# A change to a kernel

A Trainium2 kernel in raw Bass. Each change is traced through the code before it is run; then its result is given, and at the end why.

## The inputs

From the reference program:

~~~python
D_MODEL = 1024
BATCH = 1
SEQ = 512
DEPTH = 2
MIX_WIDTH = D_MODEL
HEAD_DIM = 64
N_HEADS_DIFF = MIX_WIDTH // (4 * HEAD_DIM)
N_HEADS_FOX = MIX_WIDTH // (2 * HEAD_DIM)
DIFF_WIDTH = N_HEADS_DIFF * 2 * HEAD_DIM
FOX_WIDTH = N_HEADS_FOX * HEAD_DIM
IN_WIDTH = 3 * DIFF_WIDTH + 3 * FOX_WIDTH + N_HEADS_FOX
ROT_DIM = HEAD_DIM // 4
ROPE_THETA = 500000.0
Q_BLOCK = 128
D_FF = ((8 * D_MODEL // 3 + 255) // 256) * 256
EPS = 1e-6
NEG_INF = -1e30
DEPTH_2 = 1
SB_HEADS = 8
SB_HEAD_DIM = 64
SB_WIDTH = SB_HEADS * SB_HEAD_DIM
HG_HEADS = 4
HG_KEY_DIM = 128
HG_VAL_DIM = 128
HG_KEY_WIDTH = HG_HEADS * HG_KEY_DIM
HG_WIDTH = HG_HEADS * HG_VAL_DIM
HG_CHUNK = 64
MIX_WIDTH_2 = SB_WIDTH + HG_WIDTH
FFN_HIDDEN = -(-8 * D_MODEL // (3 * 256)) * 256
IN_SIZES = (SB_WIDTH, SB_WIDTH, SB_WIDTH, HG_KEY_WIDTH, HG_KEY_WIDTH,
            HG_WIDTH, HG_WIDTH, D_MODEL, D_MODEL)
IN_WIDTH_2 = sum(IN_SIZES)
_drawn_inputs = setup_inputs
def setup_inputs(seed=0):
    out = dict(first_inputs(seed))
    for name, value in second_inputs(seed + 1).items():
        if name != "x":
            out[name + "_2"] = value
    return out
def setup_inputs(seed=0):
    import zlib
    import numpy as np
    out = dict(_drawn_inputs(seed))
    spreads = {}
    factors = {'norm1_g_2': 8.0,
     'q_norm_g_2': 26.425,
     'k_norm_g_2': 27.515,
     'lb_table_2': 8.0,
     'hg_norm_g_2': 8.0,
     'norm2_g_2': 7.617}
    for name, (base, spread) in spreads.items():
        noise = np.random.default_rng([zlib.crc32(name.encode()), seed]).standard_normal(out[name].shape)
        drawn = base * np.exp(spread * noise) if base else spread * noise
        out[name] = __import__('jax').numpy.asarray(drawn.astype(out[name].dtype))
    for name, factor in factors.items():
        out[name] = (out[name] * factor).astype(out[name].dtype)
    return out
~~~

## The kernel

This version passes the check below. Parts that the changes do not touch are left out, as marked.

~~~python
import math
from contextlib import ExitStack
import numpy as np
import concourse.bass as bass
from concourse import mybir
F32 = mybir.dt.float32
F32R = mybir.dt.float32r
BF16 = mybir.dt.bfloat16
I32 = mybir.dt.int32
ALU = mybir.AluOpType
ACT = mybir.ActivationFunctionType
AX = mybir.AxisListType
P = 128
# ... lines 14 to 18 left out
CW = 512
F = 2816
KF = F // P
HD = 64
# ... lines 23 to 32 left out
JOIN, TURN, PRODUCT, OUTPUT = 2, 5, 7, 8
# ... lines 34 to 93 left out
SIDE = [[] for _ in range(SLOTS)]
STEPS_AT = [[0] * 8 for _ in range(SLOTS)]
def spread(units, first, last):
    total = sum(STEPS_OF[kind] for kind, u in units)
# ... lines 98 to 118 left out
def build(nc, x, positions, attn_pre_g, w_in, forget_bias, lam_q1, lam_k1, lam_q2, lam_k2, diff_sub_g,
# ... lines 120 to 123 left out
    with ctx:
        def sb(name, shape, dt=F32, scope=ctx):
            return scope.enter_context(nc.sbuf_tensor(name, shape, dt))
        def sem(name):
            return ctx.enter_context(nc.semaphore(name))
        X = sb("X", [P, T, D])
        w_hi = sb("w_hi", [P, R, 2, CW], F32R)
        ring = ExitStack()
        raw = sb("raw", [P, R, 2, CW], F32, ring)
        ring.close()
        w_lo = sb("w_lo", [P, R, 2, CW], F32R)
# ... lines 135 to 155 left out
        rsum = sb("rsum", [P, 4])
        dsum = sb("dsum", [P, 8, 2])
        drec = sb("drec", [P, 8, 2])
# ... lines 159 to 191 left out
        XN = at2(0, T, D)
        raw_far = at2(24576, R, 2, CW)
        gain_rows = at2(20000, 1, P)[0:KD, 0, :]
        const_rows = at2(20128, 1, P)[:, 0, :]
        raw_mid = at2(15872, R, 2, CW)
        QA = at2(0, T, CW)
        KA = at2(2048, T, CW)
        MIX = XN
        VA = at2(4096, T, CW)
        QB = at2(6160, T, CW)
        KB = at2(8208, T, CW)
# ... lines 203 to 208 left out
        SQ = at2(21168, T, CW)
# ... lines 210 to 221 left out
        VS = at2(8192, T, CW)
        QS, KS = at2(10240, T, CW), at2(12288, T, CW)
        SQ2 = at2(15872, T, CW)
# ... lines 225 to 228 left out
        VAL, GG = at2(19968, T, CW), at2(22016, T, CW)
        GATE_SB = at2(24064, T, D)
        NE = LEVELS + 2
        LOGF = at2r(4096, T, CW)
        logf_lo = (view(GR, 0, (T, P)), view(GR, T * P, (T, P)), at2r(12672, T, P), at2r(28160, T, P))
        q_sig, logf_t, g_sig = at2(6144, 4, SEQ), at2(8448, 4, SEQ), at2(10496, T, CW)
# ... lines 235 to 241 left out
        GATE_HG = (at2(13824, T, CW), at2(6144, T, CW))
        pos_i = at2(12000, T).bitcast(I32)
        ang = at2(12016, 8, T, ROT)
        freq = at2(12304, ROT)
        fw_raw = at2(12320, DEPTH, KD, 8)
        causal_f = at2(12448, P)
        sums_f = at2(15000, LEVELS + 4, P)
        pairs_f = at2(12576, LEVELS + 1, P)
        lam_in = at2(13600, DEPTH * 4, HD)
        lam_s = at2(14112, 8)
        lam_t = at2(14120, DEPTH * 2, HD)
        PS = ctx.enter_context(nc.psum_tensor("PS", [P, 8, 512], F32))
        x_in = [sem(f"x_in{t}") for t in range(T)]
        const_in = sem("const_in")
        gain_in = sem("gain_in")
        raw_in = [sem(f"raw_in{r}") for r in range(R)]
        up_in = [sem(f"up_in{r}") for r in range(R)]
        hi_ready, lo_ready, w_used = sem("hi_ready"), sem("lo_ready"), sem("w_used")
        evac = [sem("evac0"), sem("evac1")]
        xn_ready, ts_mm, ts_hi, ts_lo = sem("xn_ready"), sem("ts_mm"), sem("ts_hi"), sem("ts_lo")
        x_ready, sq_done, ss_ready, y0_ready = sem("x_ready"), sem("sq_done"), sem("ss_ready"), sem("y0_ready")
        yg_done, tile_done, half_sq, base_ready = (
            sem(n) for n in ("yg_done", "tile_done", "half_sq", "base_ready"))
        silu_done, h_mul, h_hi, h_lo = sem("silu_done"), sem("h_mul"), sem("h_hi"), sem("h_lo")
        trig_done, lam_dots, lam_exps = sem("trig_done"), sem("lam_dots"), sem("lam_exps")
        fw_done, first_in, gain_mm, gain_done = sem("fw_done"), sem("first_in"), sem("gain_mm"), sem("gain_done")
        rows_in, rows_mm, rows_done = sem("rows_in"), sem("rows_mm"), sem("rows_done")
        dve_step, act_step, pool_step = sem("dve_step"), sem("act_step"), sem("pool_step")
        qk2_done = sem("qk2_done")
        f_mm, f_copied, f_turned, f_biased, f_log, f_gate, c_mm, c_placed = (sem(n) for n in ("f_mm", "f_copied", "f_turned", "f_biased", "f_log", "f_gate", "c_mm", "c_placed"))
        c_turned, c_copied, pair_rows_done = sem("c_turned"), sem("c_copied"), sem("pair_rows_done")
        tr_mm, tr_act, tr_dve = sem("tr_mm"), sem("tr_act"), sem("tr_dve")
        s_mm, max_done, exp_done, pt_mm, pt_ev, o_mm, o_norm = (
            sem(n) for n in ("s_mm", "max_done", "exp_done", "pt_mm", "pt_ev", "o_mm", "o_norm"))
        out_done = sem("out_done")
        lb_max, lb_exp = sem("lb_max"), sem("lb_exp")
        sig_done, qk_copied, qk_sq, log_done, f_sum, key_done = (sem(n) for n in ("sig_done", "qk_copied", "qk_sq", "log_done", "f_sum", "key_done"))
        oh_sq, hg_rstd = sem("oh_sq"), sem("hg_rstd")
        z_mm, l_done, sp_done, rest_mm, arg_done, w_exp, w_mask, av_mm, av_ev = (
            sem(n) for n in ("z_mm", "l_done", "sp_done", "rest_mm", "arg_done", "w_exp", "w_mask", "av_mm", "av_ev"))
        e_mm, e_exp, after_mm, after_exp, qe_done, ke_done, a_mm, a_sum, ket_mm, ket_ev, kv_mm, state_done, oh_mm, oh_ev = (
            sem(n) for n in ("e_mm", "e_exp", "after_mm", "after_exp", "qe_done", "ke_done", "a_mm", "a_sum", "ket_mm",
                             "ket_ev", "kv_mm", "state_done", "oh_mm", "oh_ev"))
        in2_tile, in2_ev, lf_mm, lf_act, lf_dve, gate_sig = (
            sem(n) for n in ("in2_tile", "in2_ev", "lf_mm", "lf_act", "lf_dve", "gate_sig"))
        gate_tile = sem("gate_tile")
        a_read, joined, diff_sq, diff_rstd = sem("a_read"), sem("joined"), sem("diff_sq"), sem("diff_rstd")
        y_sb_done, final_ready = sem("y_sb_done"), sem("final_ready")
        const_total = []
        BY_HALF = {"ffn0": 1, "in1": 2, "ffn1": 3, "in2": 4, "ffn2": 5}
        TS_OF = {"in0": 0, "out0": 1, "ffn0": 2, "in1": 3, "out1": 4, "ffn1": 5, "in2": 6, "branch2": 7, "out2": 8, "ffn2": 9}
        TS0, _n = {}, 0
        for _stage in TS_OF:
            TS0[_stage] = _n
            _n += 2 * KD if _stage == "in0" or _stage in BY_HALF or _stage == "out2" else KD
        weights = {}
        for l in range(DEPTH):
            weights[f"in{l}"] = w_in[l]
            weights[f"out{l}"] = w_out[l]
            weights[f"ffn{l}"] = (w_gate[l], w_up[l])
            weights[f"down{l}"] = w_down[l]
        weights["in2"] = w_in_2[0]
        weights["branch2"] = w_branch_2[0]
        weights["out2"] = w_out_2[0]
        weights["ffn2"] = (w_ffn_gate_2[0], w_ffn_up_2[0])
# ... lines 307 to 318 left out
            return turn_bank(stage) + (2 if half == 1 and k < 4 else 0) + k % 4 // 2
        def is_ffn(stage):
            return stage.startswith("ffn")
        TILED = ["out0", "down0", "out1", "down1", "out2", "down2"]
        def wait_tile(engine, stage, t):
            if t < T - 1:
                engine.wait_ge(tile_done, (T - 1) * TILED.index(stage) + t + 1)
            else:
                engine.wait_ge(w_used, 4 * (LAP0[stage] + LAPS[stage]))
        DIFF_SUMS, DIFF_ROOT = 43, 49
        def lap_subs(stage, lap3):
            return DOWN_SUBS[4 * lap3:4 * lap3 + 4] if is_down(stage) else [2] * 4
        items1 = []
        for h in range(4):
            cols = slice(h * P, (h + 1) * P)
            items1 += [(QA[:, :, cols], P, QAT[:, h, :], HD ** -0.5), (KA[:, :, cols], P, KAT[:, h, :], 1.0)]
        for h in range(4):
            cols = slice(h * P, (h + 1) * P)
            items1 += [(QB[:, :, cols], P, QBT[:, h, :], HD ** -0.5), (KB[:, :, cols], P, KBT[:, h, :], 1.0)]
        items2 = []
        for h in range(4):
            cols = slice(h * P, (h + 1) * P)
            items2 += [(QS[:, :, cols], P, [q[:, h, :] for q in QST], one_head[:, :]), (KS[:, :, cols], P, KST[:, h, :], qkg[:, 1:2])]
        units1 = [("diff", (h, m), i) for h in range(4) for i in range(T) for m in range(2)]
        units1 += [("fox", (2 * pair + m, m), i) for pair in range(4) for i in range(T) for m in range(2)]
        has_output = [not (kind == "diff" and m == 0) for kind, (h, m), i in units1]
        def outputs(u):
            return sum(has_output[:u + 1])
        def joins(u):
            return sum(1 for kind, (h, m), i in units1[:u + 1] if kind == "diff" and m == 1)
        n_out, n_join = outputs(len(units1) - 1), joins(len(units1) - 1)
        units2 = [(h, j) for h in range(8) for j in reversed(range(T))]
        sp_at = {3: 0, 2: 128, 1: 384, 0: 768}
        hg_units = [(i, h) for i in range(T) for h in range(4)]
        psum_e = PS[:, 4:6, :].rearrange("p b (l t) -> p (b l) t", t=P)
        psum_a = PS[:, 6, :].rearrange("p (l t) -> p l t", t=P)
        dtot = small[:, 4, 28:32]
        n_states = 4 * (T - 1)
        def states_before(u):
            return min(u, n_states)
        def in2_slot(j):
            return (LAP0["in2"] + WOVEN[0] + j // 4, j % 4) if j < 4 * len(WOVEN) else (LAP0["branch2"], j - 4 * len(WOVEN))
        def wait_in2(engine, c, t):
            if t < T - 1:
                engine.wait_ge(in2_tile, (T - 1) * (c - WOVEN[0]) + t + 1)
            else:
                engine.wait_ge(w_used, 4 * (LAP0["in2"] + c) + 4)
        block = ctx.enter_context(nc.Block())
        @block.sync
        def _(sp):
            def load_x(ts):
                for t in ts:
                    sp.dma_start(X[:, t, :], x[0, t * P:(t + 1) * P, :]).then_inc(x_in[t], 16)
            def load_lap(stage, lap, chunk, lap3, slots=range(R)):
                row = P * sum(sum(lap_subs(stage, before)) for before in range(lap3))
                for r, subs in enumerate(lap_subs(stage, lap3)):
                    rows = slice(row, row + subs * P)
                    row += subs * P
                    if r not in slots:
                        continue
                    dst = raw_of(stage, lap)
                    if dst is raw:
                        sp.wait_ge(w_used, 4 * (lap - 1) + r + 1)
                    elif stage == "branch2":
                        sp.wait_ge(a_mm, 2 * len(hg_units))
                        sp.wait_ge(hi_ready, 4 * (lap - 1) + r + 1)
                    elif stage == "ffn2" and isinstance(chunk, int):
                        sp.wait_ge(ts_mm, TS0["out2"] + 2 * KD)
                        sp.wait_ge(hi_ready, 4 * (lap - 1) + r + 1)
                    elif lap is not None:
                        sp.wait_ge(lo_ready, 4 * (lap - 1) + r + 1)
                    if is_ffn(stage):
                        gate, up = weights[stage]
                        half = CW // 2
# ... lines 393 to 395 left out
                        sp.dma_start(dst[:, r, :, half:CW],
                                     up[rows, bass.ds(chunk * half, half)].rearrange("(k p) n -> p k n", p=P)
                                     ).then_inc(up_in[r], 16)
                    else:
                        sp.dma_start(dst[:, r, 0:subs, :],
                                     weights[stage][rows, bass.ds(chunk * CW, CW)].rearrange("(k p) n -> p k n", p=P)
# ... lines 402 to 412 left out
            for v in (q_norm_g_2[0], k_norm_g_2[0]):
                for n in range(2):
                    sp.dma_start(const_rows[row:row + 1, HD * n:HD * n + HD], v.unsqueeze(0)).then_inc(rows_in, 16)
# ... lines 416 to 449 left out
            sp.dma_start(out[0, :, 0:CW].rearrange("(t p) n -> p t n", p=P), X[:, :, 0:CW]).then_inc(out_done, 16)
            for t in range(T):
                sp.wait_ge(final_ready, t + 2)
                sp.dma_start(out[0, t * P:(t + 1) * P, CW:D], X[:, t, CW:D]).then_inc(out_done, 16)
            sp.wait_ge(out_done, 16 * (T + 1))
        @block.gpsimd
        def _(pool):
            def lo_slot(lap, r):
                pool.wait_ge(hi_ready, 4 * lap + r + 1)
                for n in range(LO_PIECES):
                    cols = slice(n % 2 * (CW // 2), n % 2 * (CW // 2) + CW // 2)
                    last = nc.gpsimd.tensor_tensor(w_lo[:, r, n // 2, cols], raw[:, r, n // 2, cols],
                                                   w_hi[:, r, n // 2, cols].bitcast(F32), ALU.subtract)
                last.then_inc(lo_ready, 1)
            def lo_lap(stage, lap, lap3):
                for r, subs in enumerate(lap_subs(stage, lap3)):
                    if stage in BY_HALF and isinstance(lap, int):
                        seen = 4 * (BY_HALF[stage] - 1)
                        if r == 0:
                            pool.wait_ge(x_ready, seen + 2)
                        elif r == 1:
                            pool.wait_ge(xn_ready, T * TS_OF[stage] + 2)
                        elif r == 3:
                            pool.wait_ge(x_ready, seen + 4)
                    pool.wait_ge(hi_ready, 4 * lap + r + 1)
                    nc.gpsimd.tensor_tensor(w_lo[:, r, 0:subs, :], raw_of(stage, lap)[:, r, 0:subs, :],
                                            w_hi[:, r, 0:subs, :].bitcast(F32), ALU.subtract).then_inc(lo_ready, 1)
            pool.wait_ge(xn_ready, 2)
            for stage, laps in STAGES:
                if is_down(stage):
                    with pool.Fori(0, 2) as chunk:
                        for lap3 in range(3):
                            lo_lap(stage, LAP0[stage] + chunk * 3 + lap3, lap3)
                elif stage in ("out0", "out1"):
                    l = int(stage[-1])
                    lo_lap(stage, LAP0[stage], 0)
                    mixed = MIX[:, :, 0:CW]
                    pool.wait_ge(o_norm, n_out * l + n_join)
                    nc.gpsimd.tensor_tensor(SQ, mixed, mixed, ALU.mult).then_inc(diff_sq, 1)
                    pool.wait_ge(diff_rstd, l + 1)
                    for t in range(T):
                        row = MIX[:, t, 0:CW].rearrange("p (h d) -> p h d", h=4)
                        nc.gpsimd.tensor_tensor(row, row, small[:, 5, 4 * t:4 * t + 4].unsqueeze(2).to_broadcast([P, 4, P]),
                                                ALU.mult).then_inc(xn_ready, 1)
                    lo_lap(stage, LAP0[stage] + 1, 0)
                elif stage == "in2":
                    for lap in range(WOVEN[0]):
                        lo_lap(stage, LAP0[stage] + lap, 0)
                    for j in range(3):
                        lo_slot(*in2_slot(j))
                    for m, side in enumerate(SIDE):
                        for kind, u in side:
                            if kind == "sb" and u >= 3 and u - 3 < len(units2):
                                v = u - 3
                                pool.wait_ge(w_exp, v + 1)
                                diag = sb_l[v % 6][:, 0:P]
                                nc.gpsimd.tensor_tensor(diag, diag, SUMS[:, BEFORE, :], ALU.mult).then_inc(w_mask, 1)
                            if kind == "hg" and u < len(hg_units):
                                i, h = hg_units[u]
                                pool.wait_ge(e_exp, u + 1)
                                n = LEVELS
                                if i < T - 1:
                                    pool.wait_ge(after_exp, u + 1)
                                    n = LEVELS + 1
                                if u >= 2:
                                    pool.wait_ge(a_mm, 2 * (u - 1))
                                    pool.wait_ge(ket_mm, states_before(u - 1))
                                nc.gpsimd.tensor_tensor(
                                    hg_k[u % 2][:, 0:n, :], hg_e[u % 2][:, 1:n + 1, :],
# ... lines 519 to 522 left out
                elif stage == "branch2":
                    lo_lap(stage, LAP0[stage] + 1, 0)
                elif stage == "out2":
# ... lines 526 to 534 left out
        def _(act):
            steps = [0]
            roots = [0]
            def link(ins):
                steps[0] += 1
                ins.then_inc(act_step, 1)
                act.wait_ge(act_step, steps[0])
            def hi_lap(stage, lap, lap3=0, ffn_lap=None, slots=range(R)):
                for r in slots:
# ... lines 544 to 549 left out
                    nc.scalar.activation(w_hi[:, r, 0:subs, :], raw_of(stage, lap)[:, r, 0:subs, :], ACT.Copy).then_inc(hi_ready, 1)
            def hi_first(stage, slots=range(R)):
                hi_lap(stage, LAP0[stage], 0, FFN_SEEN.get(stage), slots)
            def transposed_hi(stage, late=R, ks=range(KD)):
                ts = TS_OF[stage]
                for k in ks:
# ... lines 556 to 558 left out
                    nc.scalar.activation(xt_hi[:, k, :], PS[:, turn_bank(stage) + k % 4, :], ACT.Copy,
                                         scale=gcol[:, ts, k:k + 1]).then_inc(ts_hi, 1)
            def half_hi(stage, half, ks):
                ts = TS_OF[stage]
                for k in ks:
                    act.wait_ge(ts_mm, TS0[stage] + KD * half + (k | 1) + 1)
                    nc.scalar.activation(xt_hi[:, k, 256 * half:256 * half + 256],
                                         PS[:, half_bank(stage, half, k), k % 2 * 256:k % 2 * 256 + 256], ACT.Copy,
                                         scale=gcol[:, ts, k:k + 1]).then_inc(ts_hi, 1)
            def first_root(n, count):
                link(nc.scalar.activation(small[:, 3, 0:n], small[:, 0, 0:n], ACT.Ln, scale=1.0 / count, bias=EPS))
                roots[0] += 1
                nc.scalar.activation(small[:, 1, 0:n], small[:, 3, 0:n], ACT.Exp, scale=-0.5).then_inc(y0_ready, 1)
            def norm_tile(n, t):
# ... lines 573 to 579 left out
                link(nc.scalar.activation(small[:, 3, t:t + 1], small[:, 0, t:t + 1], ACT.Ln, scale=1.0 / D, bias=EPS))
                nc.scalar.activation(small[:, 1, t:t + 1], small[:, 3, t:t + 1], ACT.Exp, scale=-0.5).then_inc(y0_ready, 1)
                roots[0] += 1
            def post_tile(stage, n_post, t, junk):
# ... lines 584 to 592 left out
                link(nc.scalar.activation(small[:, 3, t:t + 1], ssq[:, 1, t:t + 1], ACT.Ln, scale=1.0 / D,
                                          bias=vbase[:, t:t + 1]))
                nc.scalar.activation(small[:, 1, t:t + 1], small[:, 3, t:t + 1], ACT.Exp, scale=-0.5).then_inc(y0_ready, 1)
# ... lines 596 to 635 left out
            def turned_out(item, bank):
                src, rows, dst, scale = item
                if not isinstance(dst, list):
                    return nc.scalar.activation(dst, PS[0:rows, bank, :], ACT.Copy, scale=scale)
                for m in range(2):
                    last = nc.scalar.activation(dst[m], PS[:, bank, :], ACT.Copy, scale=scale[:, m:m + 1])
                return last
            def attention1(l):
# ... lines 644 to 648 left out
                nc.scalar.activation(f_rows, PS[0:16, 0, :], ACT.Copy).then_inc(f_copied, 1)
                for n, item in enumerate(items1):
                    if n == 4:
                        act.wait_ge(f_biased, l + 1)
                        link(nc.scalar.activation(fy[:, 1], fy[:, 0], ACT.Abs))
                        link(nc.scalar.activation(fy[:, 1], fy[:, 1], ACT.Exp, scale=-1.0))
                        nc.scalar.activation(fy[:, 1], fy[:, 1], ACT.Ln, bias=1.0).then_inc(f_log, 1)
                    if n % 2 == 0:
                        act.wait_ge(tr_mm, len(items1) * l + n + 1)
                        turned_out(item, 2 + n % 6).then_inc(tr_act, 1)
                b, bo, bj = len(units1) * l, n_out * l, n_join * l
                for u in range(len(units1) + TURN):
                    v = u - TURN
                    if v >= 0 and has_output[v]:
                        i = units1[v][2]
                        n = outputs(v)
                        act.wait_ge(pt_mm, bo + n)
                        if bo + n > 2:
                            act.wait_ge(o_mm, bo + n - 2)
                        nc.scalar.activation(probT[:, n % 2, 0:P * (i + 1)], PS[:, 4 + n % 2, 0:P * (i + 1)],
                                             ACT.Copy).then_inc(pt_ev, 1)
                    if u < len(units1):
                        kind, (h, m), i = units1[u]
                        act.wait_ge(max_done, b + u + 1)
                        if u >= PROBS and has_output[u - PROBS]:
                            act.wait_ge(pt_mm, bo + outputs(u - PROBS))
                        elif u >= PROBS:
                            act.wait_ge(joined, bj + joins(u - PROBS + 1))
                        elif l and u == 0:
                            act.wait_ge(pt_mm, bo)
                        if u == COLUMNS_AT:
                            act.wait_ge(c_turned, l + 1)
                            nc.scalar.activation(decayT, PS[:, COLUMNS_BANK, :], ACT.Copy).then_inc(c_copied, 1)
# ... lines 682 to 687 stand in the diff
            def product_with_post(stage, n_post, next_stage, junk):
                laps, first = LAPS[stage] // 2, first_set(stage)
                for lap in range(1, laps + 1):
                    hi_lap(stage, LAP0[stage] + lap, lap % laps)
                act.wait_ge(yg_done, n_post + 1)
                for t in range(T):
                    last = nc.scalar.activation(junk[:, t], PS[:, 4 * first + t, :].rearrange("p (k n) -> p k n", n=P), ACT.Square,
                                                accum_out=ssq[:, 0, t:t + 1])
                last.then_inc(evac[first], 1)
                for lap in range(laps + 1, 2 * laps):
                    hi_lap(stage, LAP0[stage] + lap, lap % laps)
                norm_follows(next_stage, lambda t: post_tile(stage, n_post, t, junk))
                gains = {"out0": ffn_post_g[0], "down0": attn_post_g[1], "out1": ffn_post_g[1]}
                if stage in gains:
                    act.dma_start(G[:, :], gains[stage].partition_broadcast(P)).then_inc(gain_in, 16)
            def swiglu(stage, next_stage):
                seen = FFN_SEEN[stage]
                act.preload_act_table(ACT.Silu)
                def chunk_body(c, s, last):
                    if last:
                        hi_first(next_stage)
                    else:
                        hi_lap(stage, LAP0[stage] + c + 1, 0, seen + c + 1)
                    act.wait_ge(w_used, 4 * (LAP0[stage] + c) + 4)
                    if not (isinstance(c, int) and seen + c == 0):
                        act.wait_ge(h_mul, 2 * (seen + c))
                    nc.scalar.activation(silu_g[:, :, :], PS[:, 4 * s:4 * s + 2, :], ACT.Silu).then_inc(silu_done, 1)
                chunk_body(0, 1, False)
# ... lines 716 to 727 left out
            for n in range(2):
# ... lines 729 to 732 left out
                first_root(32, HD)
            def hi_slot(lap, r):
                act.wait_ge(raw_in[r], 16 * lap + 16)
                act.wait_ge(w_used, 4 * (lap - 1) + r + 1)
                nc.scalar.activation(w_hi[:, r], raw[:, r], ACT.Copy).then_inc(hi_ready, 1)
# ... lines 738 to 741 left out
            def sb_side(u):
# ... lines 743 to 748 left out
                if u < len(units2):
# ... lines 750 to 756 left out
                    link(nc.scalar.activation(buf, buf, ACT.Exp, scale=-1.0))
# ... lines 758 to 769 left out
            def gates_side():
                for h in range(4):
                    act.wait_ge(lf_mm, h + 1)
                    nc.scalar.activation(LOGF[:, :, h * P:(h + 1) * P], PS[:, 4 + h, :].rearrange("p (t d) -> p t d", d=P),
                                         ACT.Copy).then_inc(lf_act, 1)
            def hg_side(u):
# ... lines 776 to 784 left out
                if 0 <= w < len(hg_units) and hg_units[w][1] == 3:
                    act.wait_ge(oh_sq, w + 1)
                    cols = slice(w - 3, w + 1)
                    link(nc.scalar.activation(small[:, 3, cols], small[:, 0, cols], ACT.Ln, scale=1.0 / P, bias=EPS))
                    nc.scalar.activation(small[:, 1, cols], small[:, 3, cols], ACT.Exp, scale=-0.5).then_inc(y0_ready, 1)
# ... lines 790 to 794 left out
                if 0 <= v < n_states:
                    act.wait_ge(ket_mm, v + 1)
                    nc.scalar.activation(hg_ket[:, v % 2, :], PS[:, 7, 256:256 + P], ACT.Copy).then_inc(ket_ev, 1)
# ... lines 798 to 800 left out
            def hg_norm(i):
                act.wait_ge(hg_rstd, i + 1)
                for h in range(4):
                    part = MIX[:, i, CW + h * P:CW + (h + 1) * P]
                    ins = nc.scalar.activation(part, part, ACT.Copy, scale=small[:, 5, 4 * i + h:4 * i + h + 1])
                ins.then_inc(xn_ready, 1)
            for m, side in enumerate(SIDE):
                for kind, n in side:
                    if kind == "turn":
                        turn_side(n)
                    elif kind == "sb":
                        sb_side(n)
                    elif kind == "forget":
                        forget_side()
                    elif kind == "gates":
# ... lines 816 to 825 left out
            for n in range(2):
                half = GATE_SB[:, :, n * CW:(n + 1) * CW]
# ... lines 828 to 844 left out
        def _(dve):
# ... lines 846 to 848 left out
            def link(ins):
                steps[0] += 1
                ins.then_inc(dve_step, 1)
                dve.wait_ge(dve_step, steps[0])
# ... lines 853 to 934 left out
            for m in range(2):
                rows = slice(HD * m, HD * m + HD)
                link(V.tensor_scalar(one_head[rows, m:m + 1], qkg[rows, 0:1], HD ** -0.5, None, ALU.mult))
# ... lines 938 to 964 left out
            link(V.reciprocal(lbc[:, 3, :], lbc[:, 2, :]))
# ... lines 966 to 978 left out
            def attention1(l):
                stage = f"in{l}"
                dst = (QA, KA, VA, QB, KB, None)
                for c in range(6):
                    chunk_done(stage, c)
                    src = banks(c % 2)
                    if c == 5:
                        V.tensor_copy(VB[:, :, :, 0:HD], heads(src, 8)).then_inc(evac[1], 1)
                    elif c >= 2:
                        V.tensor_copy(dst[c], src).then_inc(evac[c % 2], 1)
                        if c == 2:
                            V.memset(VB[:, :, :, HD:HD + 1], 1.0)
                            V.memset(decay, 0.0)
                            for n in range(4):
                                own = ident[:, :].rearrange("p (m r) -> p m r", m=2)[:, :, 2 * n:2 * n + 2]
                                ins = V.tensor_reduce(rsum[:, n:n + 1], own, AX.XY, ALU.add)
                            link(ins)
                            for n in range(4):
                                ins = V.tensor_scalar(pair_rows[:, n, :], SUMS[:, ONES, :], rsum[:, n:n + 1], None, ALU.mult)
                            ins.then_inc(pair_rows_done, 1)
                    else:
                        link(V.tensor_copy(dst[c], src))
                        V.memset(mark[:, c:c + 1], 1.0).then_inc(evac[c % 2], 1)
                        if l == 0 and c == 0:
                            dve.wait_ge(trig_done, 1)
                        rotary(dst[c])
                for n, (src, rows, to, scale) in enumerate(items1):
                    if n == 3:
                        dve.wait_ge(f_turned, l + 1)
                        parts = PS[:, 1, 0:T * 16].rearrange("p (t h) -> p t h", h=16)
                        link(V.tensor_tensor(fy[:, 0], parts[:, :, 0:8], fbias[:, l, :].unsqueeze(1).to_broadcast([P, T, 8]), ALU.add))
                        V.tensor_tensor(fy[:, 0], parts[:, :, 8:16], fy[:, 0], ALU.add).then_inc(f_biased, 1)
                    if n == 9:
                        dve.wait_ge(f_log, l + 1)
                        V.scalar_tensor_tensor(fy[:, 2], fy[:, 0], 0.0, fy[:, 1], ALU.min, ALU.subtract).then_inc(f_gate, 1)
                    if n % 2:
                        dve.wait_ge(tr_mm, len(items1) * l + n + 1)
                        V.tensor_scalar(to, PS[0:rows, 2 + n % 6, :], scale, None, ALU.mult).then_inc(tr_dve, 1)
                dve.wait_ge(c_mm, l + 1)
                c_sum = PS[:, SUMS_BANK, 0:T * 8].rearrange("p (t a m) -> p t a m", a=4, m=2)
                parts = [decay_r[:, :, HD * m:HD * m + 8].rearrange("p t (a b) -> p t a b", b=2) for m in range(2)]
                for m in range(2):
                    ins = V.tensor_scalar(parts[m][:, :, :, 0], c_sum[:, :, :, m], -1.0, None, ALU.mult)
                link(ins)
                for m in range(2):
                    ins = V.scalar_tensor_tensor(parts[m][:, :, :, 1], c_sum[:, :, :, m], -1.0,
                                                 parts[m][:, :, :, 0].bitcast(F32), ALU.mult, ALU.subtract)
                ins.then_inc(c_placed, 1)
# ... lines 1027 to 1045 stand in the diff
                        V.tensor_reduce(nmax[:, bank:bank + 2], PS[:, bank:bank + 2, 0:P * (i + 1)], AX.X, ALU.max,
                                        negate=True).then_inc(max_done, 2)
                    v = u - JOIN
                    if 0 <= v < len(units1) and units1[v][0] == "diff" and has_output[v]:
                        n, pair = P * (units1[v][2] + 1), (v // 2) % 8
                        dve.wait_ge(exp_done, b + v + 1)
                        link(V.reciprocal(drec[:, pair, :], dsum[:, pair, :]))
                        link(V.scalar_tensor_tensor(mixc[:, pair:pair + 1], drec[:, pair, 1:2], dsum[:, pair, 0:1],
                                                    lam[:, l:l + 1], ALU.mult, ALU.mult))
                        V.scalar_tensor_tensor(prob[:, v % PROBS, 0:n], prob[:, v % PROBS, 0:n], mixc[:, pair:pair + 1],
                                               prob[:, (v - 1) % PROBS, 0:n], ALU.mult, ALU.add).then_inc(joined, 1)
                    if 0 <= u - DIFF_SUMS < T:
                        t = u - DIFF_SUMS
                        if t == 0:
                            dve.wait_ge(diff_sq, l + 1)
                        ins = V.tensor_reduce(small[:, 0, 4 * t:4 * t + 4], SQ[:, t, :].rearrange("p (h d) -> p h d", h=4),
                                              AX.X, ALU.add)
                        if t == T - 1:
                            ins.then_inc(ss_ready, 1)
                            dve.wait_ge(ss_ready, l + 1)
                            link(V.tensor_scalar(small[:, 2, 0:16], small[:, 0, 0:16], 1.0 / (2 * HD), EPS, ALU.mult, ALU.add))
                    if u == DIFF_ROOT + 1:
                        refine(slice(0, 16)).then_inc(diff_rstd, 1)
            def product_with_post(stage, n_post, yg, next_stage):
                first = first_set(stage)
                gain = G[:, :].rearrange("p (k n) -> p k n", n=P)
                def tile(t):
                    dve.wait_ge(half_sq, 4 * n_post + t + 1)
# ... lines 1074 to 1118 left out
            for c in range(2):
# ... lines 1120 to 1128 left out
                root(32, HD)
                flat = buf.rearrange("p t (h d) -> p (t h) d", d=HD)
                V.tensor_tensor(flat, flat, small[:, 5, 0:32].unsqueeze(2).to_broadcast([P, 32, HD]),
                                ALU.mult).then_inc(qk2_done, 1)
            in2_to = {2: VS, 3: QHT, 4: KHT, 5: GG, 6: VAL, 7: GATE_SB[:, :, 0:CW], 8: GATE_SB[:, :, CW:D],
# ... lines 1134 to 1139 left out
            def turn_side(n):
                src, rows, to, scale = items2[n]
                if n % 2:
                    dve.wait_ge(tr_mm, 2 * len(items1) + n + 1)
                    V.tensor_scalar(to, PS[:, 4 + n % 4, :], scale, None, ALU.mult).then_inc(tr_dve, 1)
                yield
            def sb_side(u):
# ... lines 1147 to 1155 left out
                if v >= 0 and units2[v][1] == 0:
                    h = units2[v][0]
                    dve.wait_ge(av_mm, v + 1)
                    V.tensor_copy(MIX[:, :, h * HD:(h + 1) * HD],
                                  PS[:, 7, 0:T * HD].rearrange("p (t d) -> p t d", d=HD)).then_inc(av_ev, 1)
# ... lines 1161 to 1202 left out
            def hg_side(u):
# ... lines 1204 to 1206 left out
                if 0 <= w < len(hg_units):
# ... lines 1208 to 1210 left out
                    V.tensor_tensor(MIX[:, i, CW + h * P:CW + (h + 1) * P], PS[:, 7, 0:P], GG[:, i, cols],
# ... lines 1212 to 1245 left out
            def side_steps(side):
                for kind, u in side:
                    if kind == "turn":
                        yield from turn_side(u)
                    elif kind == "sb":
                        yield from sb_side(u)
                    elif kind == "forget":
                        yield from forget_side()
                    elif kind == "gates":
# ... lines 1255 to 1258 left out
            for m in range(SLOTS):
                for n in range(8):
                    for _ in range(STEPS_AT[m][n]):
# ... lines 1262 to 1267 left out
            for q in range(3):
                cols = slice((q // 2) * CW, (q // 2 + 1) * CW)
# ... lines 1270 to 1277 left out
            def gated_tile(t):
                gate, mixed = GATE_HG[1][:, t, :], GATE_SB[:, t, CW:D]
# ... lines 1280 to 1295 left out
            V.tensor_tensor(X[:, :, 0:CW], X[:, :, 0:CW], banks(1), ALU.add).then_inc(evac[1], 1)
            def out2_tile(t):
                wait_tile(dve, "out2", t)
                V.tensor_tensor(X[:, t, CW:D], X[:, t, CW:D], PS[:, t, :], ALU.add).then_inc(x_ready, 1)
# ... lines 1300 to 1302 left out
            V.tensor_tensor(X[:, :, 0:CW], X[:, :, 0:CW], banks(0), ALU.add).then_inc(final_ready, 1)
            for t in range(T):
                wait_tile(dve, "down2", t)
                V.tensor_tensor(X[:, t, CW:D], X[:, t, CW:D], PS[:, 4 + t, :], ALU.add).then_inc(final_ready, 1)
        @block.tensor
        def _(pe):
# ... lines 1309 to 1332 left out
            SOURCE = {"in0": XN, "ffn0": XN, "in1": XN, "ffn1": XN, "in2": XN, "ffn2": XN,
                      "out0": MIX, "out1": MIX, "branch2": MIX, "out2": GATE_SB}
# ... lines 1335 to 1484 left out
            def transpose_item(n, base, items, bank, reuse):
                src, rows, _, _ = items[n]
# ... lines 1487 to 1493 left out
            def attention1(l):
# ... lines 1495 to 1522 left out
                b, bo, bj = len(units1) * l, n_out * l, n_join * l
                for u in range(len(units1) + PRODUCT):
                    v = u - TURN
                    if 0 <= v < len(units1) and has_output[v]:
                        i = units1[v][2]
                        n = outputs(v)
                        if units1[v][0] == "diff":
# ... lines 1530 to 1532 left out
                        if bo + n > 2:
                            pe.wait_ge(pt_ev, bo + n - 2)
# ... lines 1535 to 1538 left out
                    if u < len(units1) and u % 2 == 0:
                        kind, (h, _), i = units1[u]
                        upto = P * (i + 1)
                        pair, q, kk = (h, QAT, KAT) if kind == "diff" else (h // 2, QBT, KBT)
                        halves = slice(0, HD), slice(HD, P)
                        if b + u >= 4:
                            pe.wait_ge(exp_done, b + u - 2)
                        if u == 0:
                            pe.wait_ge(pair_rows_done, l + 1)
                        if kind == "fox":
                            pe.wait_ge(c_copied, l + 1)
                        for m in range(2):
                            mm(PS[:, u % 4 + m, 0:upto], q[halves[m], pair, upto - P:upto], kk[halves[m], pair, 0:upto],
                               start=True, stop=False)
                        if kind == "fox":
                            for m in range(2):
                                mm(PS[:, u % 4 + m, 0:upto], pair_rows[halves[m], pair, :], decayT[halves[m], 0:upto],
                                   start=False, stop=False)
                        for m in range(2):
                            mm(PS[:, u % 4 + m, upto - P:upto], ident_b[:, :], causal_b[:, :], start=False,
                               stop=True).then_inc(s_mm, 1)
                    if u == COLUMNS_AT:
                        pe.wait_ge(c_placed, l + 1)
                        for t in range(T):
                            last = nc.tensor.transpose(PS[:, COLUMNS_BANK, t * P:(t + 1) * P], decay[:, t, :], ident[:, :])
                        last.then_inc(c_turned, 1)
                    v = u - PRODUCT
                    if v >= 0 and has_output[v]:
                        kind, (h, m), i = units1[v]
                        n = outputs(v)
                        pe.wait_ge(pt_ev, bo + n)
                        if bo + n > 2:
                            pe.wait_ge(o_norm, bo + n - 2)
                        if n <= 2:
                            pe.wait_ge(c_copied, l + 1)
                        for j in range(i + 1):
                            vals, width = (VA[:, j, h * P:(h + 1) * P], P) if kind == "diff" else (VB[:, j, h, :], HD + 1)
                            last = mm(PS[:, 6 + n % 2, 0:width], probT[:, n % 2, j * P:(j + 1) * P], vals,
                                      start=j == 0, stop=j == i)
                        last.then_inc(o_mm, 1)
            pe.wait_ge(first_in, 32)
            nc.tensor.transpose(PS[:, 0, 0:KD], gain_rows, ident[0:KD, 0:KD]).then_inc(gain_mm, 1)
            pe.wait_ge(gain_done, 1)
            turn_half("in0", 0, range(4))
            for l in range(DEPTH):
                project(f"in{l}")
                attention1(l)
                pe.wait_ge(o_norm, n_out * (l + 1))
                transposed_start(f"out{l}")
                two_chunks(f"out{l}", f"ffn{l}")
                swiglu(f"ffn{l}")
                two_chunks(f"down{l}", f"in{l + 1}")
            for c in range(2):
                set_free("in2", c, c)
                if c == 0:
                    chunk_by_half("in2", 0)
                else:
                    token_chunk("in2", LAP0["in2"] + c, c, 1, False)
            def in2_products(c, r):
                tiles = [(sub, t) for sub in range(2) for t in range(T)]
                if r == R - 1:
                    tiles = [(sub, t) for t in range(T) for sub in range(2)]
                pe.wait_ge(lo_ready, 4 * (LAP0["in2"] + c) + r + 1)
                for sub, t in tiles:
                    k = 2 * r + sub
                    if k == 0 and c > WOVEN[0]:
                        pe.wait_ge(in2_ev, 4 * (c - 1 - WOVEN[0]) + t + 1)
                    elif k == 0 and t == 0:
                        pe.wait_ge(evac[0], SET0["in2"][0] + 1)
                    tok = slice(t * P, (t + 1) * P)
                    if c in (3, 4):
                        last = three(PS[:, t, :], w_hi[:, r, sub, tok], w_lo[:, r, sub, tok], xt_hi[:, k, :], xt_lo[:, k, :],
                                     k == 0, k == KD - 1)
                    else:
                        last = three(PS[:, t, :], xt_hi[:, k, tok], xt_lo[:, k, tok], w_hi[:, r, sub, :], w_lo[:, r, sub, :],
                                     k == 0, k == KD - 1)
                    if (sub, t) == tiles[-1]:
                        last.then_inc(w_used, 1)
                    elif k == KD - 1:
# ... lines 1618 to 1624 left out
            def sb_steps(u):
# ... lines 1626 to 1647 left out
                if v >= 0:
# ... lines 1649 to 1654 left out
                    for i in range(j, T):
                        last = mm(PS[:, 7, i * HD:(i + 1) * HD], sb_l[v % 6][:, (i - j) * P:(i - j + 1) * P],
                                  VS[:, j, h * HD:(h + 1) * HD], start=j == T - 1, stop=j == 0, skip_group_check=True)
# ... lines 1658 to 1741 left out
            def side_steps(side):
                for kind, u in side:
                    if kind == "turn":
                        yield from turn_steps(u)
                    elif kind == "sb":
                        yield from sb_steps(u)
                    elif kind == "forget":
                        for _ in range(STEPS_OF[kind]):
                            yield
                    elif kind == "gates":
# ... lines 1752 to 1755 left out
            for m in range(SLOTS):
                for n, _ in enumerate(in2_products(WOVEN[m // 4], m % 4)):
                    for _ in range(STEPS_AT[m][n]):
# ... lines 1759 to 1803 left out
def kernel(**inputs):
# ... lines 1805 to 1812 left out
    for name, a in arrays.items():
        args.append(nc.dram_tensor(name, a.shape, mybir.dt.from_np(a.dtype), kind="ExternalInput").ap())
    args.append(nc.dram_tensor("out_0", (1, SEQ, D), F32, kind="ExternalOutput").ap())
# ... lines 1816 to 1818 left out
~~~

## The check

Each version is built for the chip and then run in the instruction-level simulator with its race detector on. The run must end, and the outputs must be finite and agree with the reference within bounds. A version can fail by a data race, a semaphore race, a deadlock, NaN or inf, wrong values, a read of memory that it has not written, or a refusal by the build. The simulator fills memory that was never written with NaN and refuses most reads of bytes that still belong to an earlier tile.

## Change 1, to the kernel above

~~~diff
--- before.py
+++ after.py
@@ -682,6 +682,13 @@
                         sums_to = dict(accum_out=dsum[:, (u // 2) % 8, m:m + 1]) if kind == "diff" else {}
                         nc.scalar.activation(prob[:, u % PROBS, 0:P * (i + 1)], PS[:, u % 4, 0:P * (i + 1)], ACT.Exp,
                                              bias=nmax[:, u % 4:u % 4 + 1], **sums_to).then_inc(exp_done, 1)
+                    v = u - OUTPUT
+                    if v >= 0 and units1[v][0] == "diff" and has_output[v]:
+                        _, (h, _), i = units1[v]
+                        n = outputs(v)
+                        act.wait_ge(o_mm, bo + n)
+                        nc.scalar.activation(MIX[:, i, h * P:(h + 1) * P], PS[:, 6 + n % 2, 0:P], ACT.Copy,
+                                             scale=drec[:, (v // 2) % 8, 0:1]).then_inc(o_norm, 1)
                     if u == DIFF_ROOT:
                         act.wait_ge(ss_ready, l + 1)
                         first_root(16, 2 * HD)
@@ -1027,19 +1034,15 @@
                 b, bo = len(units1) * l, n_out * l
                 for u in range(len(units1) + OUTPUT):
                     v = u - OUTPUT
-                    if v >= 0 and has_output[v]:
-                        kind, (h, m), i = units1[v]
+                    if v >= 0 and units1[v][0] == "fox":
+                        _, (h, _), i = units1[v]
                         n = outputs(v)
                         o = PS[:, 6 + n % 2, :]
                         dve.wait_ge(o_mm, bo + n)
-                        if kind == "fox":
-                            r = rsum[:, v % 4:v % 4 + 1]
-                            link(V.reciprocal(r, o[:, HD:HD + 1]))
-                            V.tensor_scalar(MIX[:, i, CW + h * HD:CW + (h + 1) * HD], o[:, 0:HD], r, None,
-                                            ALU.mult).then_inc(o_norm, 1)
-                        else:
-                            V.tensor_scalar(MIX[:, i, h * P:(h + 1) * P], o[:, 0:P], drec[:, (v // 2) % 8, 0:1], None,
-                                            ALU.mult).then_inc(o_norm, 1)
+                        r = rsum[:, v % 4:v % 4 + 1]
+                        link(V.reciprocal(r, o[:, HD:HD + 1]))
+                        V.tensor_scalar(MIX[:, i, CW + h * HD:CW + (h + 1) * HD], o[:, 0:HD], r, None,
+                                        ALU.mult).then_inc(o_norm, 1)
                     if u < len(units1) and u % 2 == 0:
                         i, bank = units1[u][2], u % 4
                         dve.wait_ge(s_mm, b + u + 2)
~~~

### Trace

1. The diff, hunk by hunk.
   - Hunk 1 (ScalarE loop of `attention1`): adds a block at `v = u - OUTPUT` for diff units with an output. It waits on `o_mm`, reads PSUM bank `6 + n % 2` and `drec[:, (v // 2) % 8, 0:1]`, writes `MIX[:, i, h * P:(h + 1) * P]`, and increments `o_norm`.
   - Hunk 2 (VectorE loop): narrows the guard to `units1[v][0] == "fox"`. It removes the diff branch with its `o_mm` wait, its `drec` read, its `MIX` write and its `o_norm` increment. The fox body is otherwise the same.

2. Counts. `units1` holds 4 x 4 x 2 = 32 diff units (0..31), then 32 fox units (32..63). `has_output` is false for diff with m = 0, so diff outputs sit at odd v: v = 1 gives n = 1, v = 3 gives n = 2, v = 31 gives n = 16. Fox follows with v = 32 at n = 17, v = 33 at n = 18, v = 63 at n = 48. Thus `n_out` = 48 and `n_join` = 16.

3. Does the ScalarE loop run far enough? It is `for u in range(len(units1) + TURN)`, so u = 0..68. The last diff output, v = 31, falls at u = 39. Every diff output is emitted; the negative v of u < 8 is excluded by `v >= 0`. The fox part stays in the VectorE loop, whose range reaches u = 71 and v = 63. No `o_norm` increment is lost: 16 + 32 = 48 per layer.

4. Operand legality. The input is PSUM, which ScalarE may read; the output is fp32 SBUF; the scale is a `[P, 1]` slice of `drec`, declared as `[P, 8, 2]`. The same form appears in `hg_norm` with `small[:, 5, ...]`. The names `h`, `i`, `n` and `v` are reassigned at the end of an iteration, and the next iteration sets them again before use. This closes.

5. Is `drec` written before ScalarE reads it? VectorE at u = v + 2 runs `link(V.reciprocal(drec[:, pair, :], dsum[:, pair, :]))` and, after that completes, the instruction that increments `joined`. The transpose wait on the PE lies in left-out lines; the printed chain is `pt_mm`, then ScalarE's `pt_ev`, then PE's `pt_ev` wait, then `o_mm`. The joined `prob` is what gets transposed, so that chain carries the `drec` write if the unseen wait is on `joined`. For the overwrite, `drec[:, pair]` is next written for v + 16, behind `dve.wait_ge(exp_done, b + v + 17)`. That exp stands at ScalarE u = v + 16, after the read at u = v + 8, on a queue that the Trainium skill calls strict FIFO. No fault appears.

6. Could the new wait deadlock? Take v = 31, n = 16. PE issues its product at u = 38. It needs `pt_ev` 16 (ScalarE u = 36), `o_norm` 14 (v = 27, ScalarE u = 35), and scores at u = 38 need `exp_done` 36 (ScalarE u = 35). All precede ScalarE u = 39. For the first, v = 1: PE u = 8, ScalarE u = 9, `exp_done` 6 needed, from ScalarE u = 5. No cycle shows in the printed waits.

7. Within the diff part, who releases banks 6 and 7? PE has `pe.wait_ge(o_norm, bo + n - 2)` before writing bank `6 + n % 2`. For n = 3 it needs count 1, which only ScalarE's n = 1 can give, since fox has not begun. A middle trip, n = 10, needs 8 and is the same. So far there is one incrementing engine in order.

8. What happens at the switch? Counter `o_norm` has now two incrementing engines: ScalarE for n = 16 at u = 39, and VectorE for n = 17 at u = 40. Before, both stood on VectorE in order. Does anything order VectorE's n = 17 after ScalarE's n = 16? VectorE waits `dve.wait_ge(o_mm, bo + 17)`. PE produces o_mm 17 at its u = 39 after `pt_ev` 17 (ScalarE u = 37) and `o_norm` 15 (v = 29, ScalarE u = 37). Neither requires ScalarE's u = 39 block. VectorE's own earlier waits at u = 38 are `s_mm` 40, which rest on `exp_done` 36, and the diff join of v = 31 happened at u = 33. None of these waits for o_norm 16.

9. The order actually leans the wrong way. ScalarE at u = 39 first handles v = 34, n = 19, with `act.wait_ge(o_mm, bo + n - 2)`, i.e. o_mm 17. Only after that wait, the `probT` copy and the exp of unit 39 does it reach the output of n = 16. By then o_mm 17 is complete, so VectorE has been free to do its reciprocal and scaling for n = 17 and raise `o_norm` from 15 to 16.

10. Who consumes count 16? PE's product for n = 18 (v = 33, u = 40) waits `o_norm >= 16`, meant as "n = 16 was read out of bank 6". VectorE's n = 17 increment can satisfy it as well. Do PE's other waits close it? It needs `pt_ev` 18, set at ScalarE u = 38, before the new block at u = 39. Scores at u = 40 need `exp_done` 38, set at u = 37. Transposes for v = 35 need `pt_ev` 18 and the exp of unit 35. None reaches the n = 16 read. PE may therefore overwrite bank 6 with n = 18 while ScalarE still has n = 16 to read there.

11. A second consumer: Pool waits `pool.wait_ge(o_norm, n_out * l + n_join)`, which is 16 for l = 0 and 64 for l = 1, before squaring `MIX[:, :, 0:CW]`. That count can likewise be met by 15 ScalarE increments and one VectorE increment, with the last tile of `MIX` (i = 3, h = 3) unwritten. At layer ends PE waits for all 48, so the hand-over from layer 0 fox to layer 1 diff is sound.

12. Weighing. Ranges, operands and `drec` raise nothing; the waits form no cycle. The fault is the shared `o_norm` at the diff-to-fox boundary, where two engines increment unordered and the waits at 16 can be met by either. A bank 6 data conflict and stale values would follow from it, but the ambiguous wait is passed before the conflicting write is issued. The forecast is a semaphore race, with a data race as the nearest alternative.

Verdict before the run: it fails with a semaphore race (chance of passing: 4 in 100).

### Result

The version failed with a semaphore race.

~~~text
SemaphoreRace: PE (I-8261) waits for semaphore $169 o_norm >= 16, which can be met by DVE (I-4957) (incremented it to 16) and also by Activation (I-2092) (incremented it to 17): on hardware the wait may pass after either.
~~~

## Trying a fix

Step 10 names the wait: PE's `o_norm >= 16` before product 18. Step 8 names both increments, Activation's for output 16 and DVE's for output 17, which the message shows reversed. Only VectorE's first fox output needs ordering; that also covers step 11's Pool wait.

~~~diff
--- before.py
+++ after.py
@@ -1040,4 +1040,6 @@
                         o = PS[:, 6 + n % 2, :]
                         dve.wait_ge(o_mm, bo + n)
+                        if n == n_join + 1:
+                            dve.wait_ge(o_norm, bo + n_join)
                         r = rsum[:, v % 4:v % 4 + 1]
                         link(V.reciprocal(r, o[:, HD:HD + 1]))
~~~

VectorE's increment 17 now follows all 16 from ScalarE, and its later ones follow in order; layer 1 gets 64 likewise. The risk is a cycle: ScalarE's u = 39 needs `max_done` 40 and `o_mm` 17, supplied by VectorE's u = 38 and PE's u = 39, both before VectorE's u = 40 wait matters. A hidden `drec` race would need an unseen transpose wait to be missing. A pass is likely. Chance of passing: 90 in 100.

The patched version passed the check.

The patched version passed in the simulator and was not run on a chip. The pass bears out the order that step 8 found missing, and that the added wait closes no cycle. The patch cures the fault: the increments of `o_norm` come in the order its waits assume. It gives up an overlap: VectorE's first fox output of each layer may no longer run before ScalarE's last diff output.

## Why change 1 failed

The deciding rule: an increment that a wait does not count, but that could meet it in place of one that it counted, is safe only when it is ordered after the wait or after the increments that the wait counted. The message applies it to two increments that could each meet one wait. Before the change, VectorE made both in program order, which protected these lines.

A run on a chip could be harmed too (not run): PE could write bank 6 while ScalarE reads it. The Trainium skill's PSUM page gives `PSUM_COLLISION` and wrong reads for such a pair, and a late read could take fox data.

The trace in hindsight. Steps 8 to 10 decided it, and they hold: the missing order, the reason the fox increment can come first, and PE's reuse wait. Step 5 rested on the left-out transpose wait, and said so; step 6 covered only the printed waits. The failed run settles neither, but the patched version keeps the same ScalarE output block and `drec` read, so its pass supports both in the simulator. Step 11's second consumer, Pool's wait at 16 or 64, is not named by the message; the patched version leaves that line as it was and orders VectorE's fox increments of the layer after those that it counts.

To carry over. When some increments of a counting semaphore move to another engine, take each wait on it and check that each increment that the wait does not count, by either engine, is ordered after the wait or after the increments that it counts. Here that order was missing for PE's reuse wait for a PSUM bank, at the switch from one producer to the other.
